# A change to a kernel

A Trainium2 kernel in Tile. Each change is traced through the code before it is run; then its result is given, and at the end why.

## The inputs

From the reference program:

~~~python
D_MODEL = 1024
BATCH = 1
SEQ = 256
DEPTH = 2
GRID_W = 64
CTX_LEN = 256
CHUNK = 128
GM_WIDTH = D_MODEL
GM_GROUPS = 8
GM_GROUP_DIM = GM_WIDTH // GM_GROUPS
DA_HEADS = 8
DA_HEAD_DIM = 64
DA_V_DIM = 2 * DA_HEAD_DIM
DA_QK_WIDTH = DA_HEADS * 2 * DA_HEAD_DIM
DA_V_WIDTH = DA_HEADS * DA_V_DIM
ATTN_BLOCK = 128
ROPE_BASE = 10000.0
RW_HEAD = 64
RW_WIDTH = D_MODEL
RW_HEADS = RW_WIDTH // RW_HEAD
DECAY_LORA = 64
AAA_LORA = 64
GATE_LORA = 160
N_BRANCH = 3
D_FF = ((8 * D_MODEL + 3 * 256 - 1) // (3 * 256)) * 256
RMS_EPS = 1e-6
GN_EPS = 64e-5
GM_COLS = 2 * GM_WIDTH
DA_COLS = 2 * DA_QK_WIDTH + DA_V_WIDTH
RW_COLS = 3 * RW_WIDTH + 2 * DECAY_LORA + 2 * AAA_LORA + GATE_LORA
GATE_COLS = N_BRANCH * D_MODEL
P_TOTAL = GM_COLS + DA_COLS + RW_COLS + GATE_COLS
P_SPLITS = [GM_COLS, GM_COLS + DA_COLS, GM_COLS + DA_COLS + RW_COLS]
kernel_name = 'hybrid_gmlp_diffattn_rwkv7_dit_block'
~~~

The reference program's inputs, by name, type and shape:

~~~text
x: float32 [1, 256, 1024]
c: float32 [1, 1024]
ctx: float32 [1, 256, 1024]
c_ctx: float32 [1024]
ada_w: float32 [2, 1024, 6144]
ada_b: float32 [2, 6144]
norm1_g: float32 [2, 1024]
norm2_g: float32 [2, 1024]
w_in: float32 [2, 1024, 11680]
gm_v_g: float32 [2, 1024]
gm_ws: float32 [2, 8, 128, 128]
gm_bs: float32 [2, 8, 128]
da_q_g: float32 [2, 64]
da_k_g: float32 [2, 64]
da_lambda: float32 [2, 4, 64]
da_subln_g: float32 [2, 128]
rw_mu: float32 [2, 3488]
rw_w0: float32 [2, 2, 1024]
rw_w2: float32 [2, 2, 64, 1024]
rw_a0: float32 [2, 2, 1024]
rw_a2: float32 [2, 2, 64, 1024]
rw_g2: float32 [2, 160, 1024]
rw_kk: float32 [2, 1024]
rw_ka: float32 [2, 1024]
rw_rk: float32 [2, 16, 64]
rw_ln_w: float32 [2, 1024]
rw_ln_b: float32 [2, 1024]
w_br_a: float32 [2, 1024, 1024]
w_br_b: float32 [2, 1024, 1024]
w_br_c: float32 [2, 1024, 1024]
w_o: float32 [2, 1024, 1024]
ffn_wi: float32 [2, 1024, 5632]
ffn_wo: float32 [2, 2816, 1024]
~~~

## The kernel

This version passes the check below. Parts that the changes do not touch are left out, as marked.

~~~python
import heapq
import math
from collections import deque
from itertools import chain
from contextlib import ExitStack, contextmanager
import numpy as np
import concourse.bass as bass
import concourse.tile as tile
from concourse import mybir
from concourse._compat import with_exitstack
F32 = mybir.dt.float32
F32R = mybir.dt.float32r
AF = mybir.ActivationFunctionType
ALU = mybir.AluOpType
AX = mybir.AxisListType
PSUM = bass.MemoryType.PSUM
DRAM = bass.MemoryType.DRAM
DEPTH = 2
D = 1024
KT = 8
DFF = 2816
FT = 22
CH = 32
NCH = 8
RMS_EPS = 1e-6
GN_EPS = 64e-5
KAP2 = 0.5 * math.exp(-0.5)
GM0, DA0, RW0, GT0 = 0, 2048, 5120, 8608
V_ADAB, V_N1, V_N2, V_MU, V_W0, V_A0, V_KK, V_KA, V_RK, V_LNW, V_LNB, V_SUB, V_QG, V_KG, V_LAM = (
    0, 48, 56, 64, 92, 108, 124, 132, 140, 148, 156, 164, 165, 166, 167)
NV = 173
C_ID, C_BO, C_MG, C_MN, C_RS, C_IN, C_SE = 0, 128, 256, 384, 448, 712, 744
NC_ = 872
def pair_cols(p):
    return [RW0 + 128 * p, RW0 + 1024 + 128 * p, RW0 + 2048 + 128 * p]
P, Q = (lambda k, *i: [(k, j) for j in i]), [("p", 4), ("p", 5), ("d", 2), ("d", 3), ("p", 6), ("p", 7)]
SEQ = [P("p", *range(8)) + P("d", *range(4)), P("p", *range(4)) + P("d", 0, 1) + Q]
ORDER = ("acb", "abc")
FILL, EDGE = 40, (2, 1)
def mix(a, b):
    out, j = [], 0
    for i, x in enumerate(a):
        out.append(x)
        while j < (i + 1) * len(b) // len(a):
            out.append(b[j])
            j += 1
    return out
def plan(l):
    u = []
    w = [("win", l, RW0 + 3072 + 128 * i) for i in range(4)]
    for k in range(8):
# ... lines 52 to 65 left out
        at = FILL
# ... lines 67 to 144 left out
def constants():
    c = np.zeros((128, NC_), np.float32)
    c[:, C_ID:C_ID + 128] = np.eye(128)
    r = np.arange(128)
    c[:, C_BO:C_BO + 128] = (r[:, None] // 64 == r[None] // 64)
    rr = r % 64
    slot, s = rr // 32, rr % 32
    t = np.arange(32)
    for d in range(2):
        isb = slot == (1 - d)
        st = s[:, None] < t[None]
        inc = s[:, None] <= t[None]
        c[:, C_MG + 64 * d:C_MG + 64 * d + 32] = st & ~isb[:, None]
        c[:, C_MG + 64 * d + 32:C_MG + 64 * d + 64] = inc
        c[:, C_MN + 32 * d:C_MN + 32 * d + 32] = st & isb[:, None]
    rs = np.ones((8, 33), np.float32)
    rs[:, 0] = 0
    c[:, C_RS:C_RS + 264] = rs.reshape(1, 264)
    for b in range(2):
        c[64 * b:64 * b + 64, C_IN + b] = 1
        c[b::32, C_SE + 64 * b:C_SE + 64 * b + 64] = 1
    return c
def rope_tables():
    n = 256
    row = (np.arange(n) // 64).astype(np.float32)
    colp = (np.arange(n) % 64).astype(np.float32)
    inv = (np.float32(10000.0) ** (-np.arange(0, 32, 2, dtype=np.float32) / np.float32(32))).astype(np.float32)
    ang = np.concatenate([row[:, None] * inv, colp[:, None] * inv], -1).astype(np.float32)
    ang = np.concatenate([ang, ang], -1)
    cos, sin = np.cos(ang).T.astype(np.float32), np.sin(ang).T.astype(np.float32)
    sg = np.where(np.arange(64) < 32, -1.0, 1.0).astype(np.float32)[:, None]
    sin = sin * sg
    return np.ascontiguousarray(np.concatenate([np.concatenate([cos, cos], 0), np.concatenate([sin, sin], 0)], 1))
def rev(ap):
    return ap[:, ::-1]
def v8(ap):
    return ap.rearrange("p (j i) -> p j i", i=32)
class Tile:
    __slots__ = ("kind", "group", "shape", "dt", "name", "task", "width", "hist", "left", "slot", "real", "born", "pos", "first")
    def __init__(self, kind, shape, dt, name, task, group=None):
        self.kind, self.shape, self.dt, self.name, self.task, self.group = kind, tuple(shape), dt, name, task, group
        self.width = int(np.prod(self.shape[1:]))
        self.hist, self.left, self.slot, self.real, self.born = [], 0, None, None, False
class View:
    __slots__ = ("tile", "ap", "path", "_box")
    def __init__(self, tile, ap, path=()):
        self.tile, self.ap, self.path, self._box = tile, ap, path, None
    def __getitem__(self, k):
        return View(self.tile, self.ap[k], self.path + (("__getitem__", (k,), {}),))
    def _do(self, m, /, *a, **k):
        return View(self.tile, getattr(self.ap, m)(*a, **k), self.path + ((m, a, k),))
    def rearrange(self, *a, **k):
        return self._do("rearrange", *a, **k)
    def unsqueeze(self, *a):
        return self._do("unsqueeze", *a)
    def to_broadcast(self, *a):
        return self._do("to_broadcast", *a)
    def bitcast(self, *a):
        return self._do("bitcast", *a)
    @property
    def shape(self):
        return tuple(self.ap.shape)
    @property
    def dtype(self):
        return self.ap.dtype
# ... lines 210 to 230 left out
    def real(self):
        r = self.tile.real
        for m, a, k in self.path:
            r = getattr(r, m)(*a, **k)
        return r
def run_bytes(ap):
    n = 1
    for st, c in reversed(list(ap.ap)):
        if st == n:
            n *= c
        elif c > 1:
            break
    return 4 * n
class Task:
    def __init__(self, name, cls, seq, slack, rank=None, lim=None, adm=0):
        self.adm = adm
        self.name, self.cls, self.seq, self.slack, self.lim = name, cls, seq, slack, lim
        self.rank = cls if rank is None else rank
        self.pages, self.need, self.at, self.held, self.admitted, self.sum = [], [], 0, 0, False, 0
        self.got, self.gone, self.ahead, self.banks, self.bank = set(), set(), 0, [], 0
class Op:
    __slots__ = ("eng", "call", "args", "kw", "cost", "cls", "seq", "succ", "nd", "rt", "born", "tiles", "task", "tab", "t0", "t1", "alts", "pred", "cols", "load", "tile", "port", "after", "ins")
SETS = {"ln": "natural_log_exp_and_others", "exp": "exp_and_others", "gelu": "gelu_and_others", "silu": "silu_and_others"}
TABLE = {AF.Ln: ("ln",), AF.Exp: ("ln", "exp"), AF.Tanh: ("exp", "gelu", "silu"), AF.Gelu: ("gelu",), AF.Silu: ("silu",)}
LAT, LAT_SAME = 260.0, 127.0
AGE, HYS = 1000.0, 400.0
ENTER, LEAVE = 95.0, 149.0
GIVE = 0.3
OVER = 6
KIN = 9
TICK, KEEP = 3413.0, 4100.0
def shared(eng, call, ins):
    if eng not in "VG":
        return False
    big = [x for x in ins if isinstance(x, View) and int(np.prod(x.shape[1:])) > 1]
    sb = [x for x in big if x.tile.kind != "ps"]
    if eng == "G":
        return bool(sb)
    if call in ("tensor_tensor", "scalar_tensor_tensor", "tensor_tensor_scan"):
        return len(sb) > 1
    return call in ("tensor_scalar", "tensor_copy") and len(sb) == len(big) > 0
class Order:
    def __init__(self, tc, limits, groups):
        self.tc, self.nc = tc, tc.nc
        self.limits, self.groups = limits, groups
        self.ops, self.tiles, self.n = [], [], 0
        self.task = Task("", 1, 0, 0)
        self.tasks = [self.task]
        import concourse.bacc as _bacc
        self.shadow = _bacc.Bacc("TRN2", target_bir_lowering=False, num_devices=1)
        self.aps = {}
    def tile(self, kind, shape, dt=F32, name="t", group=None):
        key = (tuple(shape), dt)
        if key not in self.aps:
            self.aps[key] = self.shadow.dram_tensor(f"s{len(self.aps)}", tuple(shape), dt).ap()
        self.n += 1
        t = Tile(kind, shape, dt, f"{name}_{self.n}", self.task, group)
        self.tiles.append(t)
        return View(t, self.aps[key])
    @contextmanager
    def part(self, name, cls, slack=2, rank=None, lim=None):
        old = self.task
        self.task = Task(name, cls, len(self.tasks), slack, rank, lim)
        self.tasks.append(self.task)
        yield self.task
        self.task = old
# ... lines 297 to 302 left out
        op.cols, op.load, op.after = cols, None, None
        op.seq, op.task = len(self.ops), self.task
        op.succ, op.nd, op.rt, op.born, op.tiles, op.pred = [], 0, 0.0, [], [], {}
        seen = set()
        for views, write in ((ins, False), (outs, True)):
# ... lines 308 to 330 left out
        for s, raw in op.pred.items():
# ... lines 332 to 373 left out
    def schedule(self):
# ... lines 375 to 377 left out
        npg = self.limits["pg"]
# ... lines 379 to 382 left out
        total = [0]
        def resv(k):
            k.sum, old = max(k.held, k.need[k.at] + k.ahead) if k.admitted else 0, k.sum
            total[0] += k.sum - old
        def can(o):
            for t in o.born:
                if t.kind in ("c", "dram"):
                    continue
                if t.kind == "pg":
                    k = t.task
                    if not k.admitted:
                        if t.pos:
                            return False
                        if total[0] + k.need[0] > npg + (OVER if k.cls in (3, 4, 5) else 0) or any((w.rank, w.seq) < (k.rank, k.seq) for w in waiting):
                            waiting.add(k)
                            return False
# ... lines 399 to 466 left out
        def push(t, what, x):
            nonlocal cnt
            cnt += 1
            heapq.heappush(ev, (t, cnt, what, x))
        win, wsum = deque(), 0.0
        tick_cols, tick_i, warm, after_tile = 0.0, 0, False, None
        def engines(o):
            return [o.eng] if o.alts is None else [o.eng] + [a[0] for a in o.alts]
# ... lines 475 to 479 left out
        def spare(o):
            c = next((a[1] for a in o.alts if a[0] == "G"), o.cost) if o.alts else o.cost
            t, asks = max(0.0, idle["V"] - now), False
            for it in ready["V"]:
                x = it[2]
                if x.seq in done_set or x is o:
                    continue
                if x.port:
                    asks = asks or can(x)
                else:
                    t += x.cost
            return t >= GIVE * c or not asks and not o.alts
# ... lines 492 to 543 left out
        while ev:
# ... lines 545 to 558 left out
            while more:
                more = False
                for e in engs:
# ... lines 562 to 579 left out
                    if o.port:
                        if e == "G" and holder["V"] is not None:
                            o.after = holder["V"]
                            c += max(0.0, held["V"] + LAT - now)
                        held[e], holder[e] = now + c, o
                    if e == "P":
# ... lines 586 to 598 left out
                    if e == "S":
                        st = max(now + 1400.0, dma_free)
                        dma_free = st + c
                        o.t1 = dma_free + 1900.0
# ... lines 603 to 607 left out
                    push(o.t1 + (0.0 if e == "S" else LAT), 1, o)
                    for s, raw in o.succ:
                        if e == "S":
                            lat = 0.0
                        elif s.eng == e and s.alts is None:
                            lat = LAT_SAME if raw and e != "P" else 0.0
                        else:
                            lat = LAT
                        s.rt = max(s.rt, o.t1 + lat)
                        s.nd -= 1
                        if s.nd == 0:
# ... lines 619 to 621 left out
        if len(order) < len(self.ops):
            raise RuntimeError(self._stuck(done_set, free, total, waiting))
        self.time = now
        order.sort(key=lambda o: (o.t0, o.seq))
        return order
    def _stuck(self, done, free, total, waiting):
        o = [o for o in self.ops if o.seq not in done]
        r = [x for x in o if x.nd == 0][:20]
        return (f"{len(o)} instructions left; free {({k: len(v) for k, v in free.items()})} reserved {total[0]} "
                f"waiting {[(w.name, w.need[0]) for w in waiting]} ready "
                f"{[(x.eng, x.call, x.task.name, [t.name for t in x.born], x.task.at, x.task.held, x.task.need[x.task.at] if x.task.need else None) for x in r]} "
                f"tasks {[(k.name, k.held, k.sum, k.at, k.ahead, k.bank) for k in self.tasks if k.sum]} "
                f"held {[t.name for t in self.tiles if t.slot is not None and t.left and t.kind in ('ps', 'ep', 'wr', 'wh')]} "
                f"first {[(k.name, k.pages[k.at][1].name, k.pages[k.at][0].nd) for k in self.tasks if k.admitted and k.at < len(k.pages)]}")
    def issue(self, pools):
# ... lines 637 to 639 left out
        def real(x):
            return x.real() if isinstance(x, View) else x
        with self.tc.manual_schedule():
            for o in order:
                for t in o.tiles:
# ... lines 645 to 650 left out
                    t.real = pools["ps" if t.kind == "ps" else "dram" if t.kind == "dram" else "sb"].tile(
                        list(t.shape), t.dt, tag=tag, name=t.name, bufs=1)
                if o.load is not None:
                    nc.scalar.preload_act_table_set(SETS[o.load])
                o.ins = getattr(eng[o.eng], o.call)(*[real(x) for x in o.args], **{k: real(v) for k, v in o.kw.items()})
                if o.after is not None:
                    self.tc.add_manual_dep(o.ins.ins, o.after.ins.ins.name, mybir.DependencyInfo(mybir.DependencyClass.Sync, mybir.DependencyReason.DATA), reason="port")
IFX, FA, PA, RD = 0, 0, 0, 2
GS = 4
NG, LG, QC = 8, 4, 4
FL = 1
PP, QA = 1, 2
SA = 4
SL = 2
RU, RF = 4, 2
PK = 6
SG, SE, FS = 1, 4, 8
WP, FP = 4, 4
GK = 9
class Kern:
    def __init__(self, ctx, tc, a, dbg=None, stop=None, npg=67, lead=-8, nw=(5, 4, 4), nsm=20, npe=3, slack=5, aslack=4, adm=(2, 2), aux=4, lim=(None, None), orank=2, oslack=2, heads=4, grank=(5, 5), **k):
        self.a, self.dbg, self.stop, self.lead, self.slack = a, dbg or {}, stop, lead, slack
        self.aslack, self.adm, self.lim, self.orank, self.oslack, self.heads, self.grank = aslack, adm, lim, orank, oslack, heads, grank
        self.pools = {
            "sb": ctx.enter_context(tc.tile_pool(name="sb", bufs=1)),
            "ps": ctx.enter_context(tc.tile_pool(name="ps", bufs=1, space=PSUM)),
            "dram": ctx.enter_context(tc.tile_pool(name="dr", bufs=1, space=DRAM)),
        }
        limits = {"pg": npg, "pe": npe, "wr": nw[0], "wh": nw[1], "wl": nw[2], "ep": 6, "sm": nsm, "Z": 2, "sp": 2,
                  "L": 1, "lt": 1, "ps": 8}
        self.R = Order(tc, limits, {"main": 2, "first": 4, "sa": SA, "sc": 2, "aux": aux, "cha": 1, "chb": 1, "yy": 1, "ada": 1, "adaT": 1})
        self.part = self.R.part
        self.plan = [u for l in range(DEPTH) for u in plan(l)]
        self.wi_, self.have = 0, {}
        self.ada = chain(self.ada_first(), *[self.ada_round(l, r) for l in range(DEPTH) for r in range(3) if l or r])
    def pg(self, s, shape=(128, 512), dt=F32, kind="pg"):
        return self.R.tile(kind, shape, dt, s)
    def ct(self, s, shape, dt=F32):
        return self.R.tile("c", shape, dt, s)
    def dram(self, s, shape):
        return self.R.tile("dram", shape, F32, s)
    def sm(self, s):
        return self.R.tile("sm", (128, 32), F32, s)
    def bank(self, s, group="aux", shape=(128, 512)):
        return self.R.tile("ps", shape, F32, s, group)
    def act(self, out, in_, f=AF.Identity, bias=0.0, scale=1.0, accum_out=None, cls=None):
        kw = dict(out=out, in_=in_, func=f, bias=bias, scale=scale)
        if accum_out is not None:
            kw["accum_out"] = accum_out
        n = int(np.prod(out.shape[1:]))
        c = (51 if in_.tile.kind == "ps" else 93) + n / 1.2 + (120 if out.shape[0] < 128 else 0) + 93 * (isinstance(bias, View) + isinstance(scale, View) + (accum_out is not None))
        return self.R.add("A", "activation", [out, accum_out], [in_, bias, scale], (), kw, c, cls, TABLE.get(f))
    def _v(self, call, out, ins, args, kw, cls, eng="V", n=None, after=()):
        n = n or int(np.prod(out.shape[1:]))
        if eng == "G":
            cost = 50 + n / 1.2 if call == "memset" else 130 + n * 0.9 if call == "tensor_copy" else 149 + 2.1 * n
        else:
            fast = call in ("tensor_scalar", "tensor_copy") and ins[0].tile.kind != "ps"
            aps = sum(isinstance(x, View) for x in ins[1:]) if call == "tensor_scalar" else call == "scalar_tensor_tensor" and isinstance(ins[1], View)
            cost = 68 + n / (0.48 if call == "tensor_tensor_scan" else 1.92 if fast else 0.96) + 61 * aps
            cost += 0 if out.shape[0] == 128 or fast else 100 if call == "tensor_tensor" and ins[0].tile.kind == "ps" else 50
        return self.R.add(eng, call, [out], ins, args, kw, cost, cls, after=after)
    def tt(self, out, a, b, op=ALU.mult, eng="V", cls=None, flex=False, after=()):
        o = self._v("tensor_tensor", out, [a, b], (out, a, b), dict(op=op), cls, eng, after=after)
        if flex:
            o.alts = [("G", 149 + 2.2 * int(np.prod(out.shape[1:])))]
        return o
    def ts(self, out, a, s1, s2=None, op0=ALU.mult, op1=None, eng="V", cls=None):
        kw = dict(op0=op0) if s2 is None else dict(op0=op0, op1=op1)
        return self._v("tensor_scalar", out, [a, s1, s2], (out, a, s1, s2), kw, cls, eng)
    def stt(self, out, a, s, b, op0=ALU.mult, op1=ALU.mult, cls=None):
        return self._v("scalar_tensor_tensor", out, [a, s, b], (), dict(out=out, in0=a, scalar=s, in1=b, op0=op0, op1=op1), cls)
    def copy(self, out, a, eng="V", cls=None):
        return self._v("tensor_copy", out, [a], (out, a), {}, cls, eng)
    def reduce(self, out, a, op, cls=None):
        return self._v("tensor_reduce", out, [a], (), dict(out=out, in_=a, op=op, axis=AX.X), cls, n=int(np.prod(a.shape[1:])))
    def zero(self, out, value=0.0, eng="G", cls=None):
        return self._v("memset", out, [], (out, value), {}, cls, eng)
    def mm(self, out, lhsT, rhs, start=True, stop=True, loose=False, cls=None, after=()):
        n, m = int(np.prod(rhs.shape[1:])), int(np.prod(lhsT.shape[1:]))
        k = lhsT.shape[0]
        cols = n * (1 if lhsT.dtype == F32R and n >= 256 else 4) * k / 128.0 * (1.0 if m == 128 else m / 144.0)
        tile = None
        if m < 128:
            cost = n * m / 76.8
            tile = (32 if k <= 32 else 64 if k <= 64 else 128, m)
        elif lhsT.dtype == F32R:
            cost = n / 2.4 + 9 + n / 60
        else:
            cost = 4 * max(n, m) / 2.4 + 2
        kw = dict(start=start, stop=stop)
        if loose:
            kw["skip_group_check"] = True
        return self.R.add("P", "matmul", [out], [lhsT, rhs], (out, lhsT, rhs), kw, cost, cls, after=after, cols=cols, tile=tile)
    def tr(self, out, in_, cls=None):
        return self.R.add("P", "transpose", [out], [in_, self.ident], (out, in_, self.ident), {}, 109.0, cls)
    def dma(self, out, in_, cls=None, after=()):
        ap = [x.ap if isinstance(x, View) else x for x in (out, in_)]
        n = 4 * int(np.prod(ap[0].shape))
        run = min(run_bytes(x) for x in ap)
        return self.R.add("S", "dma_start", [out], [in_], (), dict(out=out, in_=in_), n / 360.0 * (2 if run < 512 else 1) + 20, cls, after=after)
    def dump(self, name, v, j):
        if name in self.dbg:
            self.dma(self.dbg[name][j][:, :v.shape[1]], v)
    def wget(self, *key, pg=False, after=()):
        while key[0] != "ada" and self.plan[self.wi_][0] == "ada":
# ... lines 757 to 774 left out
        return (his, los) if los else his
    def raw(self, key, kind, after=()):
        while self.plan[self.wi_][0] == "ada":
            with self.part("ada", 8):
                next(self.ada)
        i = self.wi_
        assert self.plan[i] == key, (self.plan[i], key)
        self.wi_ += 1
        res = [self.pg("wr", kind=kind) for _ in range(2)]
        for f, t in enumerate(res):
            self.dma(t, self.a["W"][i][:, f * 512:f * 512 + 512], cls=1, after=after)
        return res
    def split(self, src, nm, n):
        if n <= 256:
            t = self.pg(nm, dt=F32R)
            hi, lo = t[:, 0:n], t[:, 256:256 + n]
        else:
            hi, lo = self.pg(nm + "h", dt=F32R)[:, :n], self.pg(nm + "l", dt=F32R)[:, :n]
        self.act(hi, src)
        self.tt(lo, src, hi.bitcast(F32), ALU.subtract, flex=True)
        return hi, lo
    def total(self, ps, x, ones, start=True, stop=True):
        hi, lo = self.split(x, "t", int(np.prod(x.shape[1:])))
        self.mm(ps, ones, hi, start, False)
        self.mm(ps, ones, lo, False, stop)
    def fetch(self, name, keys, after):
        with self.part(name, 9, rank=1):
            for key in keys:
                self.have[key] = self.wget(*key, pg=True, after=after)
    def half(self, ps, w, rhs, s, o=None, after=()):
        c = slice(None) if s is None else slice(s * 256, s * 256 + 256)
        o = c if o is None else o
        for k, (h, l) in enumerate(w):
            xh, xl = (t[:, c] for t in rhs[k])
            first = self.mm(ps[:, o], h, xh, k == 0 and not after, False, True, after=after if k == 0 else ())
            self.mm(ps[:, o], h, xl, False, False, True)
            self.mm(ps[:, o], l, xh, False, k == len(w) - 1, True)
            after = after or [first]
        return after
    def blocks(self, hi, lo):
        return [tuple(t[i // 4][:, i % 4 * 128:i % 4 * 128 + 128] for t in (hi, lo)) for i in range(8)]
# ... lines 816 to 818 left out
        ps = self.bank("mm", "first" if first else "main")
# ... lines 820 to 830 left out
    def tm(self, key, rhs, nch):
# ... lines 832 to 843 left out
        return banks
    def rsqrt(self, out, x, y0, y2, scale=1.0, eps=None, quick=False):
        bias = 0.0 if eps is None else self.eps[:, eps:eps + 1]
        self.act(y0, x, AF.Ln, scale=scale, bias=bias)
        self.act(y0, y0, AF.Exp, scale=-0.5)
        if eps is not None:
            if quick:
                self.ts(out, x, scale, (RMS_EPS, GN_EPS)[eps], ALU.mult, ALU.add)
            else:
                self.act(out, x, scale=scale, bias=bias)
            x = out
        self.tt(y2, y0, y0, flex=not quick)
        self.stt(y2, y2, -0.5, x)
        self.stt(out, y2, 1.5, y0, ALU.add, ALU.mult)
    def ready(self, after):
        self.R.add("A", "activation", [self.eps[:, 2:3]], [self.eps[:, 3:4]], (), dict(out=self.eps[:, 2:3], in_=self.eps[:, 3:4], func=AF.Ln), 94.0, 8, TABLE[AF.Ln], after)
    def norm_first(self, x):
        A, B = self.cA[0][:, 0], self.cB[0][:, 0]
        ps, acc = self.bank("nrm"), self.pg("acc")
# ... lines 863 to 868 left out
        v, y0, y2 = self.pg("nv"), self.pg("ny0"), self.pg("ny2")
# ... lines 870 to 881 left out
    def norm(self, l, which, x, n, quarters=False):
        A, B = self.cA[l][:, which], self.cB[l][:, which]
        out, half = [], range(n // 256)
        def ep(dt=F32):
            return self.pg("acc", (128, 264), dt, "ep")[:, 0:256]
# ... lines 887 to 945 left out
    def quarter(self, out, x, b):
        t = self.pg("h", dt=F32R)
        out.append((t[:, 0:256], t[:, 256:512]))
        self.act(t[:, 0:256], x, bias=b)
        if len(out) % QA:
            self.ts(x, x, b, op0=ALU.add)
        else:
            self.act(x, x, bias=b)
        self.tt(t[:, 256:512], x, t[:, 0:256].bitcast(F32), ALU.subtract, flex=True)
    def quarters(self, b, hs):
        (p, r), (q, t) = [(h[0:4], h[4:8]) for h in hs]
        X = {"11": b[0:4], "21": b[4:8], "12": b[8:12], "22": b[12:16]}
# ... lines 958 to 968 left out
    def sums_of(self, h, after):
        f, first = [], after
        for x, y in h:
            t = self.pg("f")
            o = self.tt(t, x.bitcast(F32), y.bitcast(F32), ALU.add, flex=True, after=first)
            f.append(t)
        lo, hi = slice(0, 256), slice(256, 512)
        b = [(x[:, c], y[:, c]) for c in (lo, hi) for x, y in h]
        return self.quarters(b, [[t[:, c] for t in f] for c in (lo, hi)])
    def operand(self, w, pg=False):
        hi, lo = (self.pg(x, dt=F32R, kind="pg" if pg else x) for x in ("wh", "wl"))
        self.act(hi, w, cls=1)
        self.tt(lo, w, hi.bitcast(F32), ALU.subtract, cls=1, flex=True)
        return hi, lo
    def prod(self, ps, w, x, start, pg=False):
        hi, lo = self.operand(w, pg)
        for k in range(4):
            b = slice(k * 128, k * 128 + 128)
            xh, xl = x[k]
            self.mm(ps, hi[:, b], xh, start and k == 0, False, True)
            self.mm(ps, hi[:, b], xl, False, False, True)
            self.mm(ps, lo[:, b], xh, False, k == 3, True)
    def seven(self, X, top, bottom, fin, pg=False):
# ... lines 992 to 995 left out
        self.tt(s1, a21, a22, ALU.add, cls=1, flex=True)
        self.tt(s2, s1, a11, ALU.subtract, cls=1, flex=True)
# ... lines 998 to 1003 left out
        self.tt(a21, a11, a21, ALU.subtract, cls=1, flex=True)
        self.tt(a12, a12, s2, ALU.subtract, cls=1, flex=True)
# ... lines 1006 to 1017 left out
    def silu(self, p, g, u1, u2):
        self.act(p, g, AF.Tanh, scale=0.5, cls=1)
        self.stt(p, p, 1.0, g, ALU.add, ALU.mult, cls=1)
        self.tt(p[:, 0:256], p[:, 0:256], u1, cls=1)
        self.tt(p[:, 256:512], p[:, 256:512], u2, cls=1, flex=True)
        return p
    def seven_all(self, l, X, gate):
        keys = [k for k in self.plan[self.wi_:] if k[0] == "wi"][:2 * FT]
        w, ps = {}, []
        def load(key, after=()):
            w[key[2]] = self.raw(key, "wr" if key[2] < FT else "pg", after)
        with self.part(f"ffe{l}", 9, 4, 0):
# ... lines 1030 to 1043 left out
            self.act(t, bk[0], AF.Tanh, scale=0.5, cls=1)
            self.stt(t, t, 1.0, bk[0], ALU.add, ALU.mult, cls=1)
            self.tt(t, t, bk[1], cls=1)
            ps.append(t)
# ... lines 1048 to 1066 left out
    def scaled(self, l, which, x):
        A, B = self.cA[l][:, which], self.cB[l][:, which]
        out = []
        for k in range(8):
            hi, lo = (self.pg(nm, dt=F32R)[:, 0:258] for nm in ("rh", "rl"))
            b, a = B[:, k], A[:, k, 0:1]
            self.act(hi[:, 0:256], x[k][:, 0:256], scale=a)
            self.stt(lo[:, 0:256], x[k][:, 0:256], a, hi[:, 0:256].bitcast(F32), ALU.mult, ALU.subtract)
            self.act(hi[:, 256:258], b)
            self.tt(lo[:, 256:258], b, hi[:, 256:258].bitcast(F32), ALU.subtract)
            out.append((hi, lo))
        return out
    def ada_round(self, l, r):
        ps = self.bank("ada", "ada")
# ... lines 1081 to 1101 left out
        if r == 1:
            for v in range(2):
                self.ts(self.gh[l][:, 0, v, :], self.mod[l][:, v, 16:24], 0.5)
        if r == 2:
            self.coef(l, 1, 32, 24, V_N2)
            for v in range(2):
                self.ts(self.gh[l][:, 1, v, :], self.mod[l][:, v, 40:48], 0.5)
        yield
    def ada_first(self):
        mod, vec = self.mod[0], self.vec[0]
        for k in range(8):
# ... lines 1113 to 1129 left out
            g = vec[:, V_N1 + k:V_N1 + k + 1].to_broadcast([128, 2])
            self.stt(self.cA[0][:, 0, k], mod[:, :, 8 + k], 1.0, g, ALU.add, ALU.mult)
            self.copy(self.cB[0][:, 0, k], mod[:, :, k])
        yield
    def coef(self, l, which, sc, sh, vg):
        for v in range(2):
            self.stt(self.cA[l][:, which, :, v], self.mod[l][:, v, sc:sc + 8], 1.0, self.vec[l][:, vg:vg + 8], ALU.add, ALU.mult)
            self.copy(self.cB[l][:, which, :, v], self.mod[l][:, v, sh:sh + 8])
    def setup(self):
        a = self.a
        cv = self.ct("cv", (128, 16))
        self.dma(cv, a["cv"])
        self.sil = self.ct("sil", (128, 8, 32))
        self.zero(self.sil, eng="V", cls=-2)
        act = self.act(self.sil[:, :, 0:2], cv.rearrange("p (v k) -> p k v", v=2), AF.Silu, cls=-2)
        self.eps = self.ct("eps", (128, 4))
        self.zero(self.eps[:, 0:1], RMS_EPS)
        self.zero(self.eps[:, 1:2], GN_EPS)
        self.zero(self.eps[:, 3:4], 1.0)
        self.ones = self.ct("ones", (128, 128))
        self.zero(self.ones, 1.0, eng="V")
        self.vec = [self.ct(f"vec{l}", (128, NV)) for l in range(DEPTH)]
        self.cst = self.ct("cst", (128, NC_))
        self.dma(self.cst, a["C"])
        self.ident = self.cst[:, C_ID:C_ID + 128]
        self.ones_r, self.bones_r = self.ct("onr", (128, 128), F32R), self.ct("bor", (128, 128), F32R)
        self.act(self.ones_r, self.ones)
        self.act(self.bones_r, self.cst[:, C_BO:C_BO + 128])
        self.sel = self.ct("sel", (128, 128), F32R)
        self.act(self.sel, self.cst[:, C_SE:C_SE + 128])
        for l in range(DEPTH):
            self.dma(self.vec[l], a["V"][l])
        self.mod = [self.ct(f"mod{l}", (128, 2, 48)) for l in range(DEPTH)]
        self.cA = [self.ct(f"cA{l}", (128, 2, 8, 2)) for l in range(DEPTH)]
        self.cB = [self.ct(f"cB{l}", (128, 2, 8, 2)) for l in range(DEPTH)]
        self.gh = [self.ct(f"gh{l}", (128, 2, 2, 8)) for l in range(DEPTH)]
        self.der = [self.ct(f"der{l}", (128, 128)) for l in range(DEPTH)]
        for l in range(DEPTH):
            v, d = self.vec[l], self.der[l]
            self.ts(d[:, 0:28], v[:, V_MU:V_MU + 28], -1.0, 1.0, ALU.mult, ALU.add)
            self.ts(d[:, 28:56], v[:, V_MU:V_MU + 28], 0.5)
            self.ts(d[:, 56:88], v[:, V_W0:V_W0 + 32], 0.5)
            self.ts(d[:, 88:96], v[:, V_KA:V_KA + 8], 0.5)
            self.ts(d[:, 96:104], v[:, V_KA:V_KA + 8], -0.5, 1.0, ALU.mult, ALU.add)
        self.ths = [self.ct(f"ths{i}", (128, 8, 33)) for i in range(2)]
        for t in self.ths:
            self.zero(t[:, :, 0:1])
        self.pad = [self.ct(f"pad{i}", (128, 2, 258)) for i in range(2)]
# ... lines 1178 to 1203 left out
    def late(self, after):
        self.dma(self.rope, self.a["RO"], cls=8, after=after)
        z = self.pg("zero", kind="pe")
        self.zero(z)
        for t in self.xt + self.nb + self.x2:
            t = t.rearrange("q j p t -> (q j p t)" if len(t.shape) == 4 else "q j u b s t -> (q j u b s t)")
            t = t.rearrange("(p f) -> p f", p=128)
            self.dma(t, z[:, :t.shape[1]], cls=8, after=after)
    def shift(self, ps, l, m, n, z):
        d = self.der[l]
        self.act(z[:, :n], ps[:, :n], scale=d[:, m:m + 1], cls=1)
        pd = self.pad[self.padi % 2]
        self.padi += 1
        g = n // 256
        self.act(pd[:, :g, 1:257], ps[:, :n].rearrange("p (g i) -> p g i", i=256), scale=d[:, 28 + m:29 + m], cls=1)
        z3 = z[:, :n].rearrange("p (g i) -> p g i", i=256)
        self.tt(z3, z3, pd[:, :g, 0:256], ALU.add, cls=1, flex=True)
        self.tt(z3, z3, pd[:, :g, 2:258], ALU.add, cls=1, flex=True)
    def lora_cols(self, l, h):
        zl = {}
        for i, nm in enumerate(("w", "a", "g", "g2")):
# ... lines 1225 to 1230 left out
            elif nm[0] == "g":
                self.act(z[:, :n], z[:, :n], AF.Tanh, scale=0.5, cls=1)
                self.ts(z[:, :n], z[:, :n], 0.5, 0.5, ALU.mult, ALU.add, cls=1)
            if nm == "g":
                zl[nm] = self.split(z[:, :n], "zl" + nm, n)
# ... lines 1236 to 1273 left out
                self.act(t, ps, AF.Tanh, scale=0.5, bias=d_[:, b:b + 1])
                self.dma(self.d_th[p, d][:, w, :], t)
        ps = self.bank("gg")
        zh, zlo = zl["g"]
        self.mm(ps[:, :n], gh[:, 0:128], zh, True, False)
        self.mm(ps[:, :n], gh[:, 0:128], zlo, False, False)
        self.mm(ps[:, :n], gl[:, 0:128], zh, False, False)
        self.mm(ps[:, :n], gh[0:96, 128:256], zl["g2"][0:96, :n], False, True)
        t = self.pg("gl")
        self.act(t[:, :n], ps[:, :n])
        self.dma(self.d_gl[p][:, :n], t[:, :n])
    def pair_colsg(self, l, h, p):
        for i, c in enumerate(pair_cols(p)):
            n = 512 if i or l < DEPTH - 1 else 256
            ps = self.fm(("win", l, c), h, n)
            t = self.pg("z" + "rkv"[i], kind="pe")
            self.shift(ps, l, i * 8 + p, n, t)
            self.dma(self.d_z[i, p][:, :n], t[:, :n], cls=1)
    def prep(self, l, g, seg, par, gate):
        full = seg == 0 or l < DEPTH - 1
        sl = slice(seg * 256, seg * 256 + 256)
        d_ = self.der[l]
        v_ = self.vec[l]
        pairs = (2 * g, 2 * g + 1)
        st = {"T": {}, "KBT": {}, "l": l, "g": g, "seg": seg, "full": full, "par": par}
        zt = [None] * 3
        for i in (1, 2, 0):
            if i or full:
                zt[i] = self.pg("z" + "rkv"[i], (128, 2, 256))
                self.dma(zt[i], self.d_z[i, 2 * g:2 * g + 2, :, sl].rearrange("q p t -> p q t"), after=gate)
        raw, sq, ps = self.pg("kraw"), self.pg("ksq"), self.bank("kss")
        for q, p in enumerate(pairs):
            c = slice(q * 256, q * 256 + 256)
            self.act(sq[:, c], zt[1][:, q], AF.Square, scale=v_[:, V_KK + p:V_KK + p + 1])
            self.act(raw[:, c], zt[1][:, q], scale=v_[:, V_KK + p:V_KK + p + 1])
        self.total(ps, sq, self.bones_r)
        self.ts(sq, ps, 1e-24, 65536.0, ALU.max, ALU.mult)
        y0, y2 = self.pg("ky0"), self.pg("ky2")
        self.rsqrt(sq, sq, y0, y2)
        self.stt(raw, raw, 256.0, sq)
        st["Pt"] = self.sm("Pt")
        st["V"] = [self.pg("V", (128, 2, 2, 2, 64)) for _ in range(2)]
        if full:
            st["bon"] = self.pg("bon")
            fs = self.pg("fs", (128, 2, 256))
        zvr = self.pg("zvr", (128, 2, 256))
        self.act(zvr, zt[2][:, :, ::-1])
        for q, p in enumerate(pairs):
            zr, zk, zv = (t[:, q] if t is not None else None for t in zt)
            kk = raw[:, q * 256:q * 256 + 256]
            for d in range(2):
                pv = self.bank("psV", shape=(128, 2, 2, 64))
                src = zv if d == 0 else zvr[:, q]
                for hf in range(2):
                    self.tr(pv[:, hf, :, :].rearrange("p h e -> p (h e)"), src[:, hf * 128:hf * 128 + 128])
                self.act(st["V"][d][:, q], pv)
            Nq = self.pg("N", (128, 2, 256))
            f = self.pg("f", (128, 2, 256))
            for d in range(2):
# ... lines 1333 to 1336 left out
                hs = self.ths[d]
                self.ts(hs[:, :, 1:33], v8(src(t[:, 0, :])), 1.0, op0=ALU.add)
                cs, E, Ei = (self.pg(s, (128, 264), kind="ep") for s in ("cs", "E", "Ei"))
                self._v("tensor_tensor_scan", cs, [self.cst[:, C_RS:C_RS + 264], hs], (),
                        dict(out=cs, data0=self.cst[:, C_RS:C_RS + 264], data1=hs.rearrange("p j i -> p (j i)"),
                             initial=0.0, op0=ALU.mult, op1=ALU.add), None)
                self.act(E, cs, AF.Exp, scale=-KAP2)
                self.act(Ei, cs, AF.Exp, scale=KAP2)
# ... lines 1345 to 1350 left out
                else:
                    self.ts(f[:, d], src(t[:, 1, :]), d_[:, 88 + p:89 + p], d_[:, 96 + p:97 + p], ALU.mult, ALU.add)
                self.tt(kd, src(zk), f[:, d], flex=True)
                self.stt(kb, src(t[:, 1, :]), 1.0, src(kk), ALU.add, ALU.mult)
                KB = self.pg("KB", (128, 8, 2, 32))
                self.tt(KB[:, :, sK, :], v8(kd), Ei3[:, :, 1:33], flex=True)
                self.stt(KB[:, :, sB, :], v8(kb), -0.5, Ei3[:, :, 1:33])
                w = 64 if full else 32
                if full:
                    T = [self.pg("T", (128, 8, 64)) for _ in range(2)]
                else:
                    t = self.pg("T", (128, 2, 8, 32))
                    T = [t[:, 0], t[:, 1]]
# ... lines 1364 to 1369 left out
                for j in range(8):
                    self.mm(ps[64:128, j, :w], KB[0:64, j, :, :].rearrange("p s i -> p (s i)"), T[0][0:64, j, :w])
                    self.mm(ps[0:64, j, :w], KB[64:128, j, :, :].rearrange("p s i -> p (s i)"), T[1][64:128, j, :w])
                mg = self.cst[:, C_MG + 64 * d:C_MG + 64 * d + w]
                for h in range(2):
                    o = slice(64 - 64 * h, 128 - 64 * h)
                    self.tt(T[h][o, :, :w], ps[o, :, :w], mg[o].unsqueeze(1).to_broadcast([64, 8, w]))
                N = Nq[:, d]
                mn = self.cst[:, C_MN + 32 * d:C_MN + 32 * d + 32]
                self.tt(v8(N), ps[:, :, 0:32], mn.unsqueeze(1).to_broadcast([128, 8, 32]))
                for h in range(2):
# ... lines 1381 to 1384 left out
                KP = self.pg("KP", (128, 8, 64))
# ... lines 1386 to 1395 left out
            if full:
# ... lines 1397 to 1399 left out
                self.tt(s, s, zk, flex=True)
                self.stt(t2, zr, v_[:, V_RK + p:V_RK + p + 1], s)
                ps = self.bank("bs")
                self.total(ps[:, 0:256], t2, self.bones_r)
                self.tt(st["bon"][:, q * 256:q * 256 + 256], ps[:, 0:256], zv)
        return st
    def inv(self, st):
        ns, nb, xt, x1, x2 = (x[st["par"]] for x in (self.ns, self.nb, self.xt, self.x1, self.x2))
        lanes = lambda t, b: t.rearrange("q j (u s) t -> (q j u) s t", s=32)[:, 16 * b:16 * b + 16, 16 * b:16 * b + 16]
        L = self.pg("L", (128, 16, 16), kind="L")
        for b in range(2):
            self.dma(L[64 * b:64 * b + 64], lanes(ns, b))
        two = [(q, b, slice(q * 32 + b * 16, q * 32 + b * 16 + 16), slice(16 * b, 16 * b + 16)) for q in range(2) for b in range(2)]
# ... lines 1413 to 1415 left out
        W = self.lw
# ... lines 1417 to 1428 left out
        XT, X = self.pg("XT", (128, 2, 8, 32)), self.pg("X", (128, 2, 8, 32))
# ... lines 1430 to 1434 left out
        ps = self.bank("lv")
# ... lines 1436 to 1446 left out
    def put_v(self, st, j, dst):
        hf, c = divmod(j, 4)
        for hd in range(4):
            h, d = divmod(hd, 2)
            vq = 32 * ((3 - hd) ^ 1)
            self.dma(dst[vq:vq + 32, hd, :, :], st["V"][d][32 * c:32 * c + 32, :, hf, h, :], cls=1)
    def chain(self, st):
# ... lines 1454 to 1462 left out
        for j in range(8):
# ... lines 1464 to 1478 left out
            Z = self.pg("Z", (128, 2, 64), kind="Z")
# ... lines 1480 to 1526 left out
                else:
                    self.tt(y[:, :, 4:8], y[:, :, 4:8], pt[:, :, 0], ALU.add, cls=1)
                    self.tt(y[:, :, 0:4], y[:, :, 0:4], pt[:, :, 1, ::-1, ::-1], ALU.add, cls=1)
        return steps
    def rw_out(self, st, gate):
        l, g, seg = st["l"], st["g"], st["seg"]
        v_ = self.vec[l]
        sl = slice(seg * 256, seg * 256 + 256)
        y, bon = st["y"], st["bon"]
        gl = self.pg("gl", (128, 2, 256))
        self.dma(gl, self.d_gl[2 * g:2 * g + 2, :, sl].rearrange("q p t -> p q t"), after=[gate])
        ps = self.bank("gm")
        self.total(ps, y, self.bones_r)
        dv = self.pg("gd")
        self.stt(dv, ps, -1.0 / 64, y, ALU.mult, ALU.add)
        sq = self.pg("gsq")
        self.act(sq, dv, AF.Square)
        ps = self.bank("gv")
        self.total(ps, sq, self.bones_r)
        v, y2 = self.pg("gvv"), self.pg("gy2")
        self.rsqrt(v, ps, sq, y2, 1.0 / 64, 1)
        self.tt(dv, dv, v, flex=True)
        for q in range(2):
            p = 2 * g + q
            c = slice(q * 256, q * 256 + 256)
            self.ts(dv[:, c], dv[:, c], v_[:, V_LNW + p:V_LNW + p + 1], v_[:, V_LNB + p:V_LNB + p + 1], ALU.mult, ALU.add)
        self.tt(dv, dv, bon, ALU.add, flex=True)
        self.tt(dv, dv, gl.rearrange("p q t -> p (q t)"), flex=True)
        return self.dma(self.d_c[2 * g:2 * g + 2, :, sl].rearrange("q p t -> p q t"), dv.rearrange("p (q t) -> p q t", q=2))
    def rwkv(self, l):
        steps, last, every = {}, None, []
        sts = []
        for i, (g, s) in enumerate([(g, s) for g in range(4) for s in (1, 0)]):
            gate = every[8 * (i - 2) + self.lead:][:1] if 8 * (i - 2) + self.lead >= 0 else []
            with self.part(f"rw{l}_{i}", 3, self.slack):
                st = self.prep(l, g, s, i % 2, gate)
                k = self.R.task.cls
                self.R.task.cls = 2
                self.inv(st)
                self.R.task.cls = 0
# ... lines 1567 to 1569 left out
            if st["full"]:
                with self.part(f"out{l}_{i}", 4, self.oslack, self.orank):
                    last = self.rw_out(st, steps[i][-1])
        return last
    def spill(self, l, h, c, n, dst, gate=False):
        ps = self.fm(("win", l, c), h, n)
        t = self.pg("ev", kind="pe")
        if gate:
            self.act(t[:, :n], ps[:, :n], AF.Tanh, scale=0.5, cls=1)
        else:
            self.act(t[:, :n], ps[:, :n], cls=1)
        self.dma(dst[:, :n], t[:, :n], cls=1)
    def spill_t(self, l, h, c, n, dst):
        for i, b in enumerate(self.tm(("wtm", l, c), h, n // 128)):
            t = self.pg("evt", (128, 2, 256), kind="pe")
            self.act(t, b.rearrange("p (c n) -> p c n", c=2), cls=1)
            self.dma(dst[2 * i:2 * i + 2].rearrange("c p n -> p c n"), t, cls=1)
    def attn_cols(self, l, h, g):
        n = 512 if l < DEPTH - 1 else 256
        for j in (2 * g, 2 * g + 1):
            self.spill(l, h, DA0 + 128 * j, n, self.d_q[j])
            self.spill(l, h, DA0 + 1024 + 128 * j, 512, self.d_k[j])
        self.spill_t(l, h, DA0 + 2048 + 256 * g, 512, self.d_v[g])
    def gmlp_cols(self, l, h):
        n = 512 if l < DEPTH - 1 else 256
        for j in range(8):
            self.spill(l, h, GM0 + 128 * j, n, self.d_u[j])
        for g in range(4):
            self.spill_t(l, h, GM0 + 1024 + 256 * g, n, self.d_gv[:, :, g * 256:g * 256 + 256])
    def gate_cols(self, l, h):
# ... lines 1600 to 1607 left out
        with self.part(f"quadw{l}", QC, 4, 1):
            X = self.sums_of(h, gate)
        def load(u, kind, after=()):
            return self.raw(("win", l, GT0 + 128 * u), kind, after)
        with self.part(f"gates{l}", 9, GS):
            top, bottom = load(last, "wr"), load(last + 1, "pg", [self.begun])
            for u in range(last, 24, 2):
                w = top, bottom
                if u < 22:
                    top, bottom = load(u + 2, "wr"), load(u + 3, "pg")
                def fin(p, g, y1, y2):
                    for i, xs in enumerate(([(slice(0, 512), g)], [(slice(0, 256), y1), (slice(256, 512), y2)])):
                        t = self.pg("ev", kind="pe")
                        for c, x in xs:
                            self.act(t[:, c], x, AF.Tanh, scale=0.5, cls=1)
                        self.dma(self.d_g[u + i], t, cls=1)
                for _ in self.seven(X, *w, fin):
                    pass
    def gmlp(self, l):
# ... lines 1627 to 1629 left out
        for c in range(nch):
# ... lines 1631 to 1637 left out
            for i in range(2):
                self.act(v[i], v[i], AF.Gelu)
                sq = self.pg("gsq")
                self.act(sq, v[i], AF.Square, accum_out=sm[:, i:i + 1])
                self.act(u[i], u[i], AF.Gelu)
            if first:
# ... lines 1644 to 1649 left out
            self.tt(sm[:, 2:3], sm[:, 0:1], sm[:, 1:2], ALU.add)
            self.rsqrt(r[:, 0:1], sm[:, 2:3], sm[:, 3:4], sm[:, 4:5], 1.0 / D, 0)
            for i in range(2):
                self.stt(v[i], v[i], r[:, 0:1], vg[i])
            for i in range(2):
                ps = self.bank("gf")
# ... lines 1656 to 1663 left out
    def attn(self, l):
# ... lines 1665 to 1668 left out
        with self.part(f"lam{l}", 5):
# ... lines 1670 to 1676 left out
            nl = nl[:, 4:5]
            self.stt(nl, pr[:, 3:4], -lam_init, pr[:, 2:3], ALU.add, ALU.subtract)
            self.ts(sg, v_[:, V_SUB:V_SUB + 1], 1.0 - lam_init)
        ends, outs = [], []
# ... lines 1681 to 1691 left out
    def rows_back(self, ps, rows, s):
        r, n = slice(32 * s, 32 * s + 32), ps.shape[1]
        for k, x in enumerate(rows):
            self.mm(ps, self.sel[r], x[r, :n], k == 0, k == 1)
    def attn_norms(self, l, h0, nq, gate):
        ps = self.bank("qss")
# ... lines 1698 to 1705 left out
        v, y0, y2 = (self.pg(x) for x in ("qn", "qy0", "qy2"))
# ... lines 1707 to 1709 left out
        ps, sq = self.bank("oss")[:, :nq], []
# ... lines 1711 to 1715 left out
        v, y0, y2 = (self.pg(x)[:, :nq] for x in ("on", "oy0", "oy2"))
# ... lines 1717 to 1788 left out
    def sums(self, full):
        if full:
            return [self.pg("m") for _ in range(8)]
        mp = [self.pg("m") for _ in range(4)]
        return [mp[j // 2][:, (j % 2) * 256:(j % 2) * 256 + 256] for j in range(8)]
# ... lines 1794 to 1812 left out
    def layer(self, l, x):
# ... lines 1814 to 1929 left out
        return xn
    def ffn(self, l, h, raw):
        with self.part(f"ffn{l}", 9):
            ff, t, n = [], None, 256
# ... lines 1934 to 1951 left out
    def resid(self, l, w, j, ps, xn, n):
        for s in range(n // 256):
            self.resid1(l, w, j, s, ps[:, s * 256:s * 256 + 256], xn)
    def resid1(self, l, w, j, s, ps, xn):
        x = xn[j][:, s * 256:s * 256 + 256]
        self.stt(x, ps, self.gh[l][:, w, s, j:j + 1], x, ALU.mult, ALU.add, cls=1)
    def build(self):
        self.setup()
        self.nlt = [self.ct(f"nl{l}", (128, 16)) for l in range(DEPTH)]
        x = None
        for l in range(DEPTH):
            x = self.layer(l, x)
            if self.stop == f"rw{l}":
                break
        self.R.issue(self.pools)
def host_arrays(i):
    i = {k: np.asarray(v) for k, v in i.items()}
    x = np.concatenate([i["x"][0], i["ctx"][0]], 0).T.reshape(8, 128, 512)
    cv = np.concatenate([i["c"][0].reshape(8, 128).T, i["c_ctx"].reshape(8, 128).T], 1)
    ws = i["gm_ws"].transpose(0, 3, 1, 2).reshape(DEPTH, 128, 1024)
    arr = {
        "W": pack_weights(i), "V": pack_vectors(i), "LO": pack_lora(i), "C": constants(), "RO": rope_tables(),
        "X": x, "cv": cv, "WS": ws, "BS": i["gm_bs"].reshape(DEPTH, 1024), "VG": i["gm_v_g"].reshape(DEPTH, 1024),
    }
    return {k: np.ascontiguousarray(v, dtype=np.float32) for k, v in arr.items()}
@with_exitstack
def build(ctx: ExitStack, tc, a, **k):
    Kern(ctx, tc, a, **k).build()
def kernel(**inputs):
    import concourse.bacc as _bacc
    from concourse.bass_utils import run_bass_kernel_spmd as _run
    nc = _bacc.Bacc("TRN2", target_bir_lowering=False, num_devices=1)
    arrays = host_arrays(inputs)
    a = {k: nc.dram_tensor(k, v.shape, mybir.dt.from_np(v.dtype), kind="ExternalInput").ap() for k, v in arrays.items()}
    a["OUT"] = nc.dram_tensor("OUT", (8, 128, 256), F32, kind="ExternalOutput").ap()
    with tile.TileContext(nc) as tc:
        build(tc, a)
    r = _run(nc, [arrays], core_ids=[0])
    o = np.asarray(r.results[0]["OUT"])
    return np.ascontiguousarray(o.reshape(1024, 256).T).reshape(1, 256, 1024)
~~~

## The check

Each version is built for the chip and then run in the instruction-level simulator with its race detector on. The run must end, and the outputs must be finite and agree with the reference within bounds. A version can fail by a data race, a semaphore race, a deadlock, NaN or inf, wrong values, a read of memory that it has not written, or a refusal by the build. The simulator fills memory that was never written with NaN and refuses most reads of bytes that still belong to an earlier tile. Tile gives a tile its slot at its first write; tiles of one tag take their slots in the order in which the code first writes them, while other ready work may be reordered; a deadlock over slots is found when the kernel is built. The race detector takes semaphore waits and drains, with what follows from them, as order. Queue order serves between TensorE's matmuls and transposes, except in the row-tile case below; on another engine it does not order a compute instruction's write after an earlier compute instruction's read, whatever the distance. It also counts as data races, when nothing orders them, two engines on one PSUM bank and 32-partition quadrant, reads included; two matmuls from different row tiles of one tiling mode into one bank and quadrant; and two Pool instructions in which different Q7 cores both read or both write the same 16 partitions, the cores being counted from each operand's start partition. A wait on an engine's compute instruction covers its earlier compute instructions. Most reads of SBUF or PSUM bytes last written under another tensor's name are refused, padding included.

## Change 1, to the kernel above

~~~diff
--- before.py
+++ after.py
@@ -1289,6 +1289,13 @@
             t = self.pg("z" + "rkv"[i], kind="pe")
             self.shift(ps, l, i * 8 + p, n, t)
             self.dma(self.d_z[i, p][:, :n], t[:, :n], cls=1)
+    def rows_of(self, ps, x):
+        for s in range(4):
+            self.mm(ps[32 * s:32 * s + 32], self.cst[:, C_IN:C_IN + 32], x[:, 128 * s:128 * s + 128])
+    def rows_out(self, ps, x):
+        for s in range(4):
+            r = slice(32 * s, 32 * s + 32)
+            self.mm(ps[:, 128 * s:128 * s + 128], self.cst[r, C_SE:C_SE + 128], x[r])
     def prep(self, l, g, seg, par, gate):
         full = seg == 0 or l < DEPTH - 1
         sl = slice(seg * 256, seg * 256 + 256)
@@ -1306,11 +1313,15 @@
             c = slice(q * 256, q * 256 + 256)
             self.act(sq[:, c], zt[1][:, q], AF.Square, scale=v_[:, V_KK + p:V_KK + p + 1])
             self.act(raw[:, c], zt[1][:, q], scale=v_[:, V_KK + p:V_KK + p + 1])
-        self.total(ps, sq, self.bones_r)
-        self.ts(sq, ps, 1e-24, 65536.0, ALU.max, ALU.mult)
-        y0, y2 = self.pg("ky0"), self.pg("ky2")
-        self.rsqrt(sq, sq, y0, y2)
-        self.stt(raw, raw, 256.0, sq)
+        ps = ps[:, 0:128]
+        self.rows_of(ps, sq)
+        t, y = self.pg("krow"), self.pg("ky")
+        t, y0, y2 = t[:, 0:128], y[:, 0:128], y[:, 128:256]
+        self.ts(t, ps, 1e-24, 65536.0, ALU.max, ALU.mult)
+        self.rsqrt(t, t, y0, y2)
+        kn = self.bank("knb")
+        self.rows_out(kn, t)
+        self.stt(raw, raw, 256.0, kn)
         st["Pt"] = self.sm("Pt")
         st["V"] = [self.pg("V", (128, 2, 2, 2, 64)) for _ in range(2)]
         if full:
@@ -1542,10 +1553,14 @@
         sq = self.pg("gsq")
         self.act(sq, dv, AF.Square)
         ps = self.bank("gv")
-        self.total(ps, sq, self.bones_r)
-        v, y2 = self.pg("gvv"), self.pg("gy2")
-        self.rsqrt(v, ps, sq, y2, 1.0 / 64, 1)
-        self.tt(dv, dv, v, flex=True)
+        ps = ps[:, 0:128]
+        self.rows_of(ps, sq)
+        t, y = self.pg("grow"), self.pg("gy")
+        t, y0, y2 = t[:, 0:128], y[:, 0:128], y[:, 128:256]
+        self.rsqrt(t, ps, y0, y2, 1.0 / 64, 1)
+        vb = self.bank("gvb")
+        self.rows_out(vb, t)
+        self.tt(dv, vb, dv)
         for q in range(2):
             p = 2 * g + q
             c = slice(q * 256, q * 256 + 256)
~~~

### Trace

1. The diff, hunk by hunk.
- Hunk 1 adds `rows_of` (four matmuls into `ps[32*s:32*s+32]`, stationary `cst[:, C_IN:C_IN+32]`, moving `x[:, 128*s:128*s+128]`) and `rows_out` (four matmuls into `ps[:, 128*s:128*s+128]`, stationary `cst[r, C_SE:C_SE+128]`, moving `x[r]`).
- Hunk 2, in `prep`: `total` over `sq` is replaced by `rows_of` into columns 0:128 of bank `kss`; pages `krow` and `ky` replace `ky0` and `ky2`; a new bank `knb` (group `aux`) is filled by `rows_out` and read by `stt`.
- Hunk 3, in `rw_out`: the same with banks `gv` and `gvb` and pages `grow` and `gy`; the product becomes `self.tt(dv, vb, dv)` without `flex`.

2. Constants. Are the stationary operands written and in range? `self.dma(self.cst, a["C"])` fills all `NC_ = 872` columns under the name `cst`. `C_IN = 712` gives columns 712:744. `C_SE = 744` gives 744:872, ending exactly at the edge. `c[64*b:64*b+64, C_IN+b] = 1` makes column 0 the indicator of partitions 0-63 and column 1 that of 64-127; columns 2 to 31 stay zero from `np.zeros`. `c[b::32, C_SE+64*b:C_SE+64*b+64] = 1` puts ones in rows 0, 32, 64, 96 over columns 0:64 and in rows 1, 33, 65, 97 over columns 64:128. Both slices hold defined values.

3. `rows_of` by hand. The contraction is K = 128, with M = 32 and N = 128, all fp32.
- s=0: output partitions 0-31, `sq[:, 0:128]`.
- s=1: partitions 32-63, `sq[:, 128:256]`.
- s=2: partitions 64-95, `sq[:, 256:384]`.
- s=3: partitions 96-127, `sq[:, 384:512]`.

Row 32s+b holds the sum over head b for column chunk s; rows 32s+2 to 32s+31 hold 0. `sq` is written in full beforehand: by `act(sq[:, c], ..., AF.Square)` for q = 0, 1 in `prep`, and by `self.act(sq, dv, AF.Square)` in `rw_out`. Does one `start=True` matmul damage another's result? Each is a complete group in its own quadrant, and the Trainium skill, PSUM — Partial Sum Buffer, states that the zero region is the bank times the written quadrants and that bits are cleared, not data. All four use the same 128 rows and different quadrants, so they are column tiles and no row-tile pair exists here. The 128 x 128 block is written whole before the first reader.

4. The zero rows: do they produce NaN or inf? In `prep`, `ts(t, ps, 1e-24, 65536.0, ALU.max, ALU.mult)` turns 0 into 6.55e-20. `Ln` gives about -44.2, and `Exp` with scale -0.5 gives y0 ≈ 3.9e9. Then y2 = 1.5e19, times -0.5·x gives -0.5, and `out` = (−0.5 + 1.5)·y0 ≈ 3.9e9, which is finite. With `eps=None`, `x` and `out` are both `t`; `x` is last read in `self.stt(y2, y2, -0.5, x)`, ahead of the final write. In `rw_out`, the bias `GN_EPS` gives x = 6.4e-4 and y0 ≈ 39.5. These rows later meet zero weights, and 0 times a finite value is 0. `y0 = y[:, 0:128]` and `y2 = y[:, 128:256]` are disjoint, and each is written before it is read.

5. Values of `rows_out`. `out[m, 128s+n]` is the sum over the 32 rows of `cst[32s+i, C_SE+m] * t[32s+i, n]`. For m < 64 this selects row 32s, and for m ≥ 64 row 32s+1. That is the factor of the head that owns partition m, at column 128s+n, which is what the block-ones `total` gave before. Columns 0:512 of `knb` and `gvb` are all written. The arithmetic agrees with the old code.

6. Array tiling of `rows_out`. The contraction is K = 32, with M = 128 and N = 128. The Trainium skill, TensorE: Matmul & The Clock Gate, states that the row position follows the start partition of `lhsT` and `rhs`, and that K = 32 matmuls at different 32-row groups run at the same time, starting a few nanoseconds apart.
- s=0: rows 0-31, writes `kn[:, 0:128]`, bytes 0-511 of the bank, partitions 0-127.
- s=1: rows 32-63, writes bytes 512-1023, partitions 0-127.
- s=2: rows 64-95, bytes 1024-1535.
- s=3: rows 96-127, bytes 1536-2047.

`self.bank("knb")` is one (128, 512) fp32 tile, 2048 bytes per partition, which is one bank. So four different row tiles of one tiling mode (32 rows by 128 columns) each write all four quadrants of the same bank.

7. Does anything order these four? `self.mm(ps[:, 128*s:128*s+128], self.cst[r, C_SE:C_SE+128], x[r])` passes no `after`. The outputs are disjoint column ranges and the inputs are only read, so no data dependence joins them. In `issue`, the only printed manual edge is `if o.after is not None`, and the printed setter is `if e == "G" and holder["V"] is not None`, which does not reach TensorE. All four read `t`, written whole by the last `stt` of `rsqrt`; a wait on that VectorE instruction releases them together and says nothing about completion among them. What remains is queue order, which the check does not accept across row tiles. Tile gives two TensorE instructions queue order only, and one PSUM tile per row tile would be safe here. The PSUM page cited in step 3 says that different row tiles may not use one bank at once, and that disjoint columns do not help. The TensorE branch of `schedule` and most of `add` are left out, and nothing is assumed of them.

8. Does existing row-tiled code contradict this? In `prep`, `ps[64:128, j, :w]` comes from rows 0:64 and `ps[0:64, j, :w]` from rows 64:128: different row tiles, but quadrants 2-3 against 0-1, so no shared quadrant. `rows_back` keeps one `s` for both matmuls of a call; its callers are left out. Neither printed form has the shape of `rows_out`. Could other work fall between the four and order them? That would need, between each of the three neighbouring pairs, a semaphore chain through another engine, in all 16 calls of `prep` (8 per layer) and 12 calls of `rw_out` (8 plus 4). Four matmuls that all wait for the same write of `t` make that implausible. The finding is a PSUM bank conflict among the matmuls of `rows_out`.

9. Remaining operands. `stt(raw, raw, 256.0, kn)` and `tt(dv, vb, dv)` each have one PSUM tensor input on VectorE, and dropping `flex` keeps GpSimd off PSUM. The `tt(y2, y0, y0, flex=...)` inside `rsqrt` has SBUF operands starting at partition 0 only. In `rw_out` the PSUM input `ps` is read by two ScalarE activations and by no other engine. Partition starts 0, 32, 64 and 96 are listed tile positions, and `lhsT` and `rhs` share `r`.

10. Removed blocks and space. Each removed `total` takes its `split` with it: two pages and the waits on them. Page demand falls. Each task takes one more `aux` bank; `kss` is last read by `ts` before `knb` is first written, and `gv` likewise before `gvb`, so the peak held per task need not rise. The bank accounting in `can` and `take` is left out.

11. Weighing. Values, ranges and first writes close in steps 2 to 5, and operand legality in step 9. A stall in the scheduler from the extra bank would come at build time, but no printed line points to it. The row-tile conflict of steps 6 and 7 follows from printed lines and would arise in the first `prep` (l=0, g=0, seg=1) at bank `knb`. The forecast is that the build succeeds and the race detector reports unordered matmuls from different row tiles in one bank and quadrant.

Verdict before the run: it fails with a data race (chance of passing: 10 in 100).

### Result

The version failed with a data race.

~~~text
PsumBankConflict: PSUM bank conflict (core 0): PE WRITE(knb_1218_1590) and the earlier PE WRITE(knb_1218_1590) both use PSUM bank 3, partitions 0-31, and nothing orders them: the earlier instruction is PE instruction #525 and engine PE is only synchronized with PE instructions through #508. PSUM collision: two Tensor Engine matmuls from different row tiles (stationary operands at SBUF partitions 0 and 32, tiling mode 32x128) write the same PSUM bank quadrant (partitions 0-127 and 0-127) without ordering. The PE array runs different row tiles of one tiling mode concurrently; on trn2 this is NRT error 1004 (PSUM_COLLISION) at 4 or more fp32 columns per matmul and silently wrong sums at 1-2 columns.
Prior Instruction I-1591 :  PE Matmult wait:S[DVE_49]>=187 out=[dt.float32@knb_1218_1590_set:[[512, 128], [1, 128]]] in=[dt.float32@krow_1216_1503_set:[[512, 32], [1, 128]], dt.float32@cst_7_87_set+744:[[872, 32], [1, 128]]] start_tensor_calc=True stop_tensor_calc=True tile_size=(32, 128) tile_position=(0, 0) 
Current Instruction I-1598 :  PE Matmult out=[dt.float32@knb_1218_1590_set+128:[[512, 128], [1, 128]]] in=[dt.float32@krow_1216_1503_set+16384:[[512, 32], [1, 128]], dt.float32@cst_7_87_set+28648:[[872, 32], [1, 128]]] start_tensor_calc=True stop_tensor_calc=True tile_size=(32, 128) tile_position=(32, 0) 
~~~

## Trying a fix

Steps 6 and 7 found this fault: PE #525 is the second matmul of `rows_out`, at SBUF partition 32, behind the one at 0, both into `knb`, bank 3, mode 32x128. A repair must leave one row tile per bank; one full-height matmul mends `gvb` too.

~~~diff
--- before.py
+++ after.py
@@ -1294,7 +1294,10 @@
             self.mm(ps[32 * s:32 * s + 32], self.cst[:, C_IN:C_IN + 32], x[:, 128 * s:128 * s + 128])
     def rows_out(self, ps, x):
+        b = self.pg("rows")
+        self.zero(b, eng="V")
         for s in range(4):
             r = slice(32 * s, 32 * s + 32)
-            self.mm(ps[:, 128 * s:128 * s + 128], self.cst[r, C_SE:C_SE + 128], x[r])
+            self.copy(b[r, 128 * s:128 * s + 128], x[r])
+        self.mm(ps, self.cst[:, C_SE:C_SE + 128], b)
     def prep(self, l, g, seg, par, gate):
         full = seg == 0 or l < DEPTH - 1
~~~

The page holds `t` in four diagonal blocks and zero elsewhere, so one K = 128 matmul gives the same 512 columns with no second row tile. The risk is one more page per call: `sq` is dead by then, leaving `t`, `y` and `rows` where the old code held three. Each copy keeps its partition start. A page stall or another fault hidden until now remains possible, but no printed line points to one. Chance of passing: 82 in 100.

The patched version passed the check.

The patch cures the fault: one 128-row matmul per call writes the bank. The run confirms values and build, not a chip, where the patched version was not run. It gives up the four separate row tiles for a memset and four copies. "PE #525 is the second matmul" is false: #525 is "the earlier instruction", at partition 0. "must leave one row tile per bank" is too strict: a semaphore wait between the matmuls would also order them.

## Why change 1 failed

The rule comes from the message and from the Trainium skill, PSUM — Partial Sum Buffer: different row tiles of one tiling mode may not write one bank and quadrant together. That page measured error 1004 from 4 fp32 columns upward and these matmuls write 128, so a chip would be harmed too (not run). Before the change, `total` contracted all 128 partitions of `self.bones_r`, so queue order served.

The trace in hindsight. Steps 6 and 7 decided it, and both hold.

Step 7 could not see most of `add` or the TensorE branch of `schedule`; the message settles that doubt, since it reports the pair as unordered. Step 10 lacked the bank accounting of `can` and `take`; the build succeeded, so the extra `aux` bank caused no deadlock. The page accounting, on which the page risk of the fix rests, is partly left out too; the passing run shows that the extra page did not stall the build. Step 8 judged it implausible that other work would separate the four, and the message bears that out for one pair. Step 11 placed the conflict in the first `prep`; the message confirms `knb` but does not name the call. The patched version passed with the rest of the change in place, so the check found no second fault behind this one.

To carry over. When a change slices `lhsT` and `rhs` to fewer than 128 partitions at different starts, so that the matmuls fall in different row tiles, check whether they write the same PSUM bank and quadrant with no semaphore wait to order them. Disjoint columns and queue order do not separate row tiles of one tiling mode in one bank and quadrant, whereas a 128-partition contraction with zeros outside the wanted blocks of one operand stays in one row tile.
